# A change to a kernel

A Trainium2 kernel in raw Bass. Each change is traced through the code before it is run; then its result is given, and at the end why.

## The inputs

From the reference program:

~~~python
D_MODEL = 2048
BATCH = 1
SEQ = 256
DEPTH = 1
HEAD_DIM = 64
Q_BLOCK = 128
A_GROUPS = ((128, 1), (512, 4), (2048, 16))
A_HEADS_PER_GROUP = 4
A_HEADS = A_HEADS_PER_GROUP * len(A_GROUPS)
B_HEADS = 8
B_KV_HEADS = 2
B_WINDOW = 128
C_HEADS = 12
C_KV_HEADS = 2
CMP_BLOCK = 32
CMP_STRIDE = 16
CMP_HIDDEN = 256
SLC_BLOCK = 64
SLC_TOPK = 16
C_WINDOW = 512
N_BRANCHES = 3
D_FF = 5632
RMS_EPS = 1e-6
NEG_INF = -1e30
A_OUT = A_HEADS_PER_GROUP * HEAD_DIM
B_OUT = B_HEADS * HEAD_DIM
C_OUT = C_HEADS * HEAD_DIM
A_QKV_COLS = 3 * A_HEADS * HEAD_DIM
B_Q_COLS = B_HEADS * HEAD_DIM
B_KV_COLS = 2 * B_KV_HEADS * HEAD_DIM
C_Q_COLS = C_HEADS * HEAD_DIM
C_KV_COLS = 6 * C_KV_HEADS * HEAD_DIM
C_GATE_COLS = 3 * C_HEADS
GATE_COLS = N_BRANCHES * D_MODEL
IN_COLS = A_QKV_COLS + B_Q_COLS + B_KV_COLS + C_Q_COLS + C_KV_COLS + C_GATE_COLS + GATE_COLS
DEPTH_2 = 2
GRID_W = 64
D_MIX = D_MODEL
N_MIXERS = 4
D_GROUP = D_MIX // N_MIXERS
N_NA_HEADS = D_GROUP // HEAD_DIM
def setup_inputs(seed=0):
    out = dict(first_inputs(seed))
    for name, value in second_inputs(seed + 1).items():
        if name != "x":
            out[name + "_2"] = value
    return out
def setup_inputs(seed=0):
    import zlib
    import numpy as np
    out = dict(_drawn_inputs(seed))
    spreads = {}
    factors = {'qk_gain': 3.149,
     'sinks': 8.0,
     'cmp_pos': 8.0,
     'ffn2_norm': 2.83,
     'norm_g_2': 8.0,
     'b_ada_2': 7.006,
     'na_rel_bias_2': 8.0,
     'conv_b_2': 8.0,
     'conv_ln_g_2': 8.0,
     'conv_ln_b_2': 8.0,
     'final_g_2': 5.523}
    for name, (base, spread) in spreads.items():
        noise = np.random.default_rng([zlib.crc32(name.encode()), seed]).standard_normal(out[name].shape)
        drawn = base * np.exp(spread * noise) if base else spread * noise
        out[name] = __import__('jax').numpy.asarray(drawn.astype(out[name].dtype))
    for name, factor in factors.items():
        out[name] = (out[name] * factor).astype(out[name].dtype)
    return out
~~~

## The kernel

This version passes the check below. Parts that the changes do not touch are left out, as marked.

~~~python
from contextlib import ExitStack
from math import prod
import numpy as np
import concourse.bass as bass
from concourse import mybir
F32 = mybir.dt.float32
F32R = mybir.dt.float32r
ALU = mybir.AluOpType
ACT = mybir.ActivationFunctionType
AXX = mybir.AxisListType.X
P = 128
S = 256
TT = S // P
D = 2048
DC = D // P
FF = 5632
FC = FF // P
DH = 64
EPS = 1e-6
W2 = 2 * P
KC = 4
SLAB = KC * W2
RING = 4
SPLIT_FFN, SPLIT_MIX = 4, 3
WN, WK = 512, 2
DOWN = FC // WK
NCMP, CMP_STRIDE, CMP_END = 15, 16, 31
TAPS = 31
SHIFT = 16
SQUARE = 32
GU_GROUPS, DOWN_GROUPS = FF // WN, D // WN
GU_SLABS = 16 * GU_GROUPS
FFN_SLABS, FFN_GROUPS = GU_SLABS + DOWN * DOWN_GROUPS, GU_GROUPS + DOWN_GROUPS
PROJ, GATES, BRANCH, OUTG = 18, 24, 24, D // WN
BR_SLABS = 4 + 8 + 16
MIX_SLABS = 4 * PROJ + 4 + 8 + 4 * GATES + BR_SLABS + 8 * OUTG
MIX_GROUPS = PROJ + 1 + GATES + BRANCH + OUTG
PIECE = 26
LAY_SLABS, LAY_GROUPS = 4 * PIECE + 4 + 8 * OUTG, PIECE + 4 + OUTG
S_F1, S_MIX = 0, FFN_SLABS
S_F2 = S_MIX + MIX_SLABS
S_LAY = [S_F2 + FFN_SLABS, S_F2 + FFN_SLABS + LAY_SLABS]
S_END = S_LAY[1] + LAY_SLABS
G_F1, G_MIX = 0, FFN_GROUPS
G_F2 = G_MIX + MIX_GROUPS
G_LAY = [G_F2 + FFN_GROUPS, G_F2 + FFN_GROUPS + LAY_GROUPS]
G_END = G_LAY[1] + LAY_GROUPS
X_READY = [G_F1, G_MIX, G_F2, G_LAY[0], G_LAY[1], G_END]
def bank_pairs():
    pairs = []
    for first, groups, ups in ((G_F1, FFN_GROUPS, GU_GROUPS), (G_MIX, MIX_GROUPS, 0), (G_F2, FFN_GROUPS, GU_GROUPS),
                               (G_LAY[0], LAY_GROUPS, 0), (G_LAY[1], LAY_GROUPS, 0)):
        start = 1 - pairs[-1] if pairs else 0
        pairs += [1 - start] * ups + [(start + i) % 2 for i in range(groups - ups)]
# ... lines 55 to 67 stand in the diff
def proj_at(p):
    return S_MIX + 4 * p + 2 * min(max(p - CMP_P0, 0), CMP_STEPS)
S_CG = proj_at(PROJ)
S_GATES = S_CG + 4
NORMED = {1: (0, 2, 0), 2: (2, 2, 0), 3: (4, 2, 0), 4: (6, 2, 1), 5: (8, 2, 1), 6: (10, 2, 1),
          10: (12, 2, 2), 11: (14, 2, 2), 12: (16, 1, 3), 13: (17, 2, 4), 14: (19, 2, 4), 15: (21, 2, 4),
          16: (23, 1, 5), 17: (24, 1, 5)}
VALUES = {7: (0, 2), 8: (2, 2), 9: (4, 2), 12: (6, 1), 16: (7, 1), 17: (8, 1)}
CMP_GROUP = 0
LAST_OF = ((0, 6, 9), (4, 12, 12), (12, 17, 17))
HEADS_AT = {6: 0, 10: 1, 14: 2, 18: 3, 22: 4}
A_COLS, B_Q, C_Q, C_KV = 2304, 2304, 3072, 3840
CGATE0, GATE0 = 4608, 4644
NEG = 1e33
def slopes(n):
    return [float(v) for v in np.float32(2.0) ** (np.float32(-8.0) * np.arange(1, n + 1, dtype=np.float32) / np.float32(n))]
SL_A, SL_B, SL_C = slopes(12), slopes(8), slopes(12)
HALF = S // 2 + 1
CONST, _at = {}, 0
for _name, _w in (("ident", P), ("ones", P), ("blocks", P), ("eps", 1),
                  ("dist", 5 * S), ("cdist", 2 * NCMP), ("cmask", 2 * NCMP),
                  ("cos", S), ("sin", S), ("dpos", 2 * S), ("dneg", 2 * S),
                  ("dft", 2 * P), ("dcos", 2 * HALF), ("dsin", 2 * HALF), ("wmask", DH)):
    CONST[_name] = (_at, _at + _w)
    _at += _w
CONST_COLS = _at
PIECES = (10, 11, 2, 3, 4, 6, 7, 8, 0, 1, 5, 9, 12)
OUT_ORDER = ((0, 0, 4), (1, 0, 4), (0, 4, 8), (1, 4, 8), (2, 0, 8), (3, 0, 8))
OUT_DONE = (12, 16, 24, 32)
GATE_AT = (5, 9, 21, 29)
BASE_END, MIX_END = CONST["eps"][1], CONST["cmask"][1]
def constant_table():
    c = np.zeros((P, CONST_COLS), np.float32)
    def put(name, value):
        a, b = CONST[name]
        c[:value.shape[0], a:b] = value
    p = np.arange(P)
    put("ident", np.eye(P))
    put("ones", np.ones((P, P)))
    put("blocks", (p[:, None] // DH == p[None, :] // DH).astype(float))
    put("eps", np.full((P, 1), EPS))
    t = np.arange(S)
    d = t[:, None] - t[None, :]
    def tiles(keep, dist=d):
        m = np.where(keep, dist, NEG)
        return m[P:, :]
    put("dist", np.concatenate([tiles((d >= 0) & (d <= 128)), tiles((d >= 0) & (d % 4 == 0)),
                                tiles((d >= 0) & (d % 16 == 0)), tiles((d >= 0) & (d <= 127)),
                                tiles(d >= 0)], axis=1))
    dc = t[:, None] - (CMP_STRIDE * np.arange(NCMP) + CMP_END)[None, :]
    put("cdist", np.concatenate([np.where(dc >= 0, dc, NEG)[:P], np.where(dc >= 0, dc, NEG)[P:]], 1))
    put("cmask", np.concatenate([(dc >= 0)[:P], (dc >= 0)[P:]], 1).astype(float))
    half = DH // 2
    inv = np.float32(10000.0) ** (-np.arange(half, dtype=np.float32) / np.float32(half))
    ang = (t.astype(np.float32)[:, None] * inv[None, :]).astype(np.float64)
    put("cos", np.cos(ang).T[p % half])
    put("sin", np.sin(ang).T[p % half] * np.where(p % DH < half, -1.0, 1.0)[:, None])
    dts = (t[None, :] - t[:, None]).astype(float)
    put("dpos", np.concatenate([np.maximum(dts, 0)[:P], np.maximum(dts, 0)[P:]], 1))
    put("dneg", np.concatenate([np.maximum(-dts, 0)[:P], np.maximum(-dts, 0)[P:]], 1))
    a = 2 * np.pi * np.outer(p, p) / P
    put("dft", np.concatenate([np.cos(a), np.sin(a)], 1))
    a = 2 * np.pi * (np.outer(t, t) % S) / S
    n = 1 / np.sqrt(S * P)
    put("dcos", np.concatenate([n * np.cos(a)[:P, :HALF], n * np.cos(a)[P:, :HALF]], 1))
    put("dsin", np.concatenate([-n * np.sin(a)[:P, :HALF], -n * np.sin(a)[P:, :HALF]], 1))
    col = p % DH
    start = np.clip(col - 8, 0, DH - 16)
    kc = np.arange(DH)
    put("wmask", np.where((kc[None] >= start[:, None]) & (kc[None] < start[:, None] + 16), 0.0, -1e30))
    return c
PARAM_TILES = [
    [("ffn1_norm", 16)],
    [("mix_norm", 16), ("ffn2_norm", 16), ("cmp_pos", 32), ("qk_gain", 6), ("norm_g_2", 32)],
    [("b_ada_2", 96), ("c_2", 16)],
    [("conv_w_2a", 124)], [("conv_w_2b", 124)],
    [("conv_b_2", 8), ("conv_ln_g_2", 8), ("conv_ln_b_2", 8)],
]
PCOL, _at = {}, 0
for _tile in PARAM_TILES:
# ... lines 148 to 153 left out
SILU = AT + 2 * FC * S
ADA_RING = SILU + 2 * WN
ADA_ACC = ADA_RING + 2 * SLAB
# ... lines 157 to 185 left out
UN = max(DIST + MIX_END - BASE_END, ADA_ACC + 2 * WN)
# ... lines 187 to 191 left out
assert YRS + S <= LATE_AT and FINAL_B + D <= CT and DIAG + 2 * WN <= UPAD
# ... lines 193 to 206 left out
def build(nc, a, out, const, marks, final):
    ctx = ExitStack()
    with ctx:
# ... lines 210 to 225 left out
        ssq = sb("ssq", [P, 2, TT, 4])
# ... lines 227 to 253 left out
        ada_split = over("ada_split", [P, 2, WN], F32R, u_at + ADA_ACC)
# ... lines 255 to 257 left out
        ps = ctx.enter_context(nc.psum_tensor("ps", [P, 8, 512], F32))
        def u(start, *shape):
            v = U[0:shape[0], start:start + prod(shape[1:])]
            if len(shape) == 3:
                v = v.rearrange("p (a b) -> p a b", a=shape[1])
            if len(shape) == 4:
                v = v.rearrange("p (a b c) -> p a b c", a=shape[1], b=shape[2])
            return v
# ... lines 266 to 301 left out
        ada_step, ada_load, ada_red = sem("ada_step"), sem("ada_load"), sem("ada_red")
        ada_split_done, ada_picked = sem("ada_split_done"), sem("ada_picked")
# ... lines 304 to 336 left out
        def wide_slabs(w, col, k0=0, k1=DC // WK):
            for k in range(k0, k1):
                n = len(slabs)
                wide.append(n)
                slabs.append([(stage_view(n, WK, WN), rows(w, k * WK, WK)[:, :, col:col + WN])])
        def ffn_slabs(w_gu, w_down):
            for j in range(GU_GROUPS):
                wide_slabs(w_gu, j * WN)
                wide_slabs(w_gu, FF + j * WN)
            for g in range(DOWN_GROUPS):
                wide_slabs(w_down, g * WN, 0, DOWN)
        def stream():
# ... lines 349 to 374 left out
            for p in range(OUTG):
                wide_slabs(a["w_out"][0], p * WN)
            ffn_slabs(a["ffn2_w_gu"][0], a["ffn2_w_down"][0])
            for l in range(2):
# ... lines 379 to 386 left out
                for p, q0, q1 in OUT_ORDER:
                    wide_slabs(a["w_out_2"][l], p * WN, q0, q1)
# ... lines 389 to 403 left out
        nth, nth_pool, nth_vec, slot, before, _user, _k = {}, {}, {}, {}, {}, {}, 0
# ... lines 405 to 433 left out
        def slab_part(n, which, width=SLAB):
# ... lines 435 to 549 left out
        def _(sp):
# ... lines 551 to 555 left out
            def load_ada(f, m):
# ... lines 557 to 561 left out
                sp.dma_start(u(ADA_RING, P, 2, WK, WN)[:, m % 2], w[:, k * WK:(k + 1) * WK, b * WN:(b + 1) * WN]
# ... lines 563 to 576 left out
            for b in range(4):
                cols = slice(b * WN, (b + 1) * WN)
# ... lines 579 to 622 left out
        def _(pool):
# ... lines 624 to 627 left out
            for n in range(S_END):
                if n == S_MIX + 8:
                    pool.wait_ge(slab_done, S_MIX)
                    pool.wait_ge(ada_red, ADA_GROUPS)
# ... lines 632 to 634 left out
                if n == S_LAY[0] + 3:
                    pool.wait_ge(slab_done, S_LAY[0])
                    pool.wait_ge(ada_red, 2 * ADA_GROUPS)
# ... lines 638 to 656 left out
        def _(pe):
# ... lines 658 to 722 left out
            def wide_passes(pair, n, stationary, first, last):
                w = [slab_part(n, i).rearrange("p (c w) -> p c w", c=WK) for i in range(2)]
                pe.wait_ge(hi_done, nth[n])
                for kk in range(WK):
# ... lines 727 to 731 left out
                for kk in range(WK):
                    for T in range(TT):
                        ins = mm(ps[:, 2 * pair + T, :], stationary(kk, 0)[:, T * P:(T + 1) * P], w[1][:, kk, :],
                                 start=False, stop=last and kk == WK - 1)
                ins.then_inc(slab_done, 1)
            def last_passes(pair, n, stationary, r):
                w = [slab_part(n, i).rearrange("p (c w) -> p c w", c=WK) for i in range(2)]
                pe.wait_ge(hi_done, nth[n])
                for T in range(TT):
                    for kk in range(WK):
# ... lines 742 to 745 left out
                    for kk in range(WK):
                        ins = mm(ps[:, 2 * pair + T, :], stationary(kk, 0)[:, T * P:(T + 1) * P], w[1][:, kk, :],
                                 start=False, stop=kk == WK - 1)
# ... lines 749 to 760 left out
            def turn(r, b, src, T):
                for c in range(4):
                    at = b * WN + c * P
# ... lines 764 to 772 left out
            def ada_reduce(f, b):
                if f + b == 0:
                    pe.wait_ge(*act_out.after("ones"))
                pe.wait_ge(ada_split_done, ADA_GROUPS * f + b + 1)
                if ADA_GROUPS * f + b > 0:
                    pe.wait_ge(ada_picked, ADA_GROUPS * f + b)
                for i in range(2):
                    last = mm(ps[:, 4, :], ones_r[:, :], ada_split[:, i, :], start=i == 0, stop=i == 1)
                last.then_inc(ada_red, 1)
            def ffn(f, s0, g0, r):
                def between(i):
                    for b in range(ADA_GROUPS):
                        if ADA_AT[8 * b + 7] + ADA_SUM == i:
                            ada_reduce(f, b)
                for j in range(GU_GROUPS):
                    for side in range(2):
# ... lines 789 to 792 left out
                        for q in range(8):
# ... lines 794 to 796 left out
                            wide_passes(PAIR[g0] if side else gate_acc(f), n, lambda kk, i, q=q: hx[:, i, WK * q + kk, :], q == 0, q == 7)
# ... lines 798 to 804 left out
                s1, g1 = s0 + GU_SLABS, g0 + GU_GROUPS
                for d in range(DOWN_GROUPS):
# ... lines 807 to 811 left out
                    for q in range(DOWN):
                        n = s1 + DOWN * d + q
                        if d == 0 and q == DOWN - 2:
                            pe.wait_ge(act_lo, GU_GROUPS * (f + 1))
                        act_ = lambda kk, i, q=q: ats[:, i, (WK * q + kk) * S:(WK * q + kk + 1) * S]
                        if (d, q) == (DOWN_GROUPS - 1, DOWN - 1):
                            last_passes(PAIR[g1 + d], n, act_, r + 1)
                        else:
                            wide_passes(PAIR[g1 + d], n, act_, q == 0, q == DOWN - 1)
# ... lines 821 to 1028 left out
            for p in range(OUTG):
                pe.wait_ge(evacuated, g + p - 1)
                for q in range(8):
                    if p == 0:
                        pe.wait_ge(*merged_ready.after(q))
                    merged_ = lambda kk, i, q=q: msp[:, i, WK * q + kk, :]
# ... lines 1035 to 1040 left out
            for l in range(2):
# ... lines 1042 to 1095 left out
                        last.then_inc(*pe_out.mark("fp", l, c))
                    if p == 21:
                        pe.wait_ge(*vec_out.after("ysum", l))
                        mm(ps[:, 1, 0:S], ones, yrs, start=True, stop=True).then_inc(*pe_out.mark("mean", l))
                    if p == 23:
                        pe.wait_ge(*vec_out.after("qsum", l))
                        mm(ps[:, 1, 0:S], ones, yrs, start=True, stop=True).then_inc(*pe_out.mark("var", l))
                g, n = g0 + PIECE, s0 + 4 * PIECE
                def head_norms():
                    for c in range(2):
                        pe.wait_ge(*act_out.after("rsq", l, c))
                        mm(ps[:, 6 + c, :], blocks, u(LSQ + 512 * c, P, 512), start=True, stop=True).then_inc(*pe_out.mark("rstat", l, c))
                def square_product(k, moving):
                    pe.wait_ge(*slab_loaded(n + k))
                    pe.wait_ge(evacuated, g + k - 1)
                    for c in range(2):
                        for j in range(4):
                            last = mm(acc(g + k)[:, c * S:(c + 1) * S], stage_view(n + k, KC, W2)[:, j, c * P:(c + 1) * P],
                                      moving[:, j, :], start=j == 0, stop=j == 3)
                    last.then_inc(slab_done, 1)
                pe.wait_ge(*vec_out.after("fy", l, 3))
                square_product(0, fx)
                head_norms()
                square_product(1, fx)
                pe.wait_ge(*act_out.after("csilu", l))
                square_product(2, cy)
                square_product(3, cy)
                g, n = g + 4, n + 4
                for p, q0, q1 in OUT_ORDER:
                    if q0 == 0:
                        pe.wait_ge(evacuated, g + p - 1)
                    for q in range(q0, q1):
                        if p == 0 and q in (0, 4, 6):
                            pe.wait_ge(*h_ready.after("cat", l, {0: 0, 4: 1, 6: 2}[q]))
                        cat = lambda kk, i, q=q: hx[:, i, WK * q + kk, :]
                        if (p, q) == (OUTG - 1, 7):
                            last_passes(PAIR[g + p], n, cat, 4 + l)
                        else:
                            wide_passes(PAIR[g + p], n, cat, q == 0, q == 7)
                        n += 1
                        if q == 3:
                            pe.wait_ge(*vec_out.after("diag", l, p))
                            if p > 1:
                                pe.wait_ge(*act_out.after("gate_b", l, p - 2))
                            mm(ps[:, 6 + p % 2, :], ones, u(DIAGS[p % 2], P, WN), start=True, stop=True
                               ).then_inc(*pe_out.mark("gate_b", l, p))
        @block.scalar
        def _(act):
            fn = nc.scalar.activation
            def chained(ins, *key):
                ins.then_inc(*act_out.mark(*key))
                act.wait_ge(*act_out.after(*key))
            act.dma_start(base[:, 0:P], const[:, 0:P]).then_inc(ident_in, 16)
            for b in range(4):
                cols = slice(b * WN, (b + 1) * WN)
                act.dma_start(x[:, 1, cols], a["x"][0, P:2 * P, cols]).then_inc(x_in[b], 16)
                if b == 0:
                    act.dma_start(rowbuf[0:16, 0, :], by_rows(a["ffn1_norm"][0])).then_inc(gain_in, 16)
            act.dma_start(base[:, P:BASE_END], const[:, P:BASE_END]).then_inc(const_in, 16)
            nc.scalar.preload_act_table_set("silu_and_others")
            cursor = [0]
            def rounded_part(n):
                return fn(slab_part(n, 0, size(n)), stage[:, n % RING, 0:size(n)], ACT.Copy)
            def round_upto(n):
                while cursor[0] <= min(n, len(slabs) - 1):
                    m = cursor[0]
                    if m not in plain:
                        act.wait_ge(*slab_loaded(m))
                        if before[m] is not None:
                            act.wait_ge(slab_done, before[m] + 1)
                        rounded_part(m).then_inc(hi_done, 1)
                    cursor[0] += 1
            square_n = [0]
            def squares(r, b):
                if b == 3:
                    nc.scalar.preload_act_table_set("sqrt_and_others")
                for T in range(TT):
                    if r > 0 and b == 3 and T == 0:
                        act.wait_ge(*x_half.after(r))
                    elif r > 0:
# ... lines 1176 to 1182 stand in the diff
                act.wait_ge(*mean_done.after(r))
                fn(root[:, r % 2, :], meansq[:, r % 2, :], ACT.Sqrt, bias=eps, scale=1.0 / D).then_inc(*root_done.mark(r))
            def round_h(r, b, gain):
                act.wait_ge(*(block_turned if by_blocks(r, b) else turned).after(r, b))
                for c in range(4):
                    m = 4 * b + c
                    last = fn(hx[:, 0, m, :], turned_x(r, b, c), ACT.Identity, scale=gain[:, m:m + 1])
                    if c % 2:
                        last.then_inc(*rounded.mark(r, b, c // 2))
            def gain_h(r, b, gain, shift):
                act.wait_ge(*turned.after(r, b))
                if b > 1:
                    act.wait_ge(*h_ready.after(r, b - 2))
                for c in range(4):
                    m = 4 * b + c
                    last = fn(shifted(b)[:, c, :], turn_bank(r, b, c // 2)[:, c % 2, :], ACT.Identity, scale=gain[:, m:m + 1],
                              bias=shift[:, m:m + 1])
                    if c % 2:
                        last.then_inc(*gained.mark(r, b, c // 2))
            def silu(f, j, s0, r):
                act.wait_ge(slab_done, s0 + 16 * j + 8)
                act.wait_ge(*rstd_ready.after(r))
                if f + j > 0:
                    act.wait_ge(act_turned, GU_GROUPS * f + j)
                for T in range(TT):
                    last = fn(u(SILU, P, TT, WN)[:, T, :], ps[:, 2 * gate_acc(f) + T, :], ACT.Silu, scale=rstd[:, r, T:T + 1])
                last.then_inc(silu_done, 1)
            def round_act(f, j):
                act.wait_ge(act_turned, GU_GROUPS * f + j + 1)
                for k in range(2):
                    fn(ats[:, 0, (4 * j + 2 * k) * S:(4 * j + 2 * k + 2) * S], ps[:, 6 + k, :], ACT.Copy).then_inc(act_hi, 1)
            def late_params():
                act.wait_ge(small_in, SMALL)
                fn(lgt[:, 0, :], logit[:, :, :].rearrange("p a b -> p (a b)"), ACT.Abs).then_inc(*act_out.mark("labs"))
                act.wait_ge(*act_out.after("labs"))
                fn(lgt[:, 1, :], lgt[:, 0, :], ACT.Exp, scale=-1.0).then_inc(*act_out.mark("lexp"))
                act.wait_ge(*vec_out.after("par", 2))
                fn(cact[:, :], pcol("c_2", 0, DC), ACT.Silu).then_inc(*act_out.mark("cact"))
            def ffn_act(f, s0, g0, r):
                for j in range(GU_GROUPS):
                    for q in range(16):
                        round_upto(s0 + 16 * j + q)
                        if j > 0 and q == 10:
                            round_act(f, j - 1)
                        if (f, j) == (0, 0) and q in (4, 5):
                            act.wait_ge(*h_ready.after(0, 3))
                            squares(0, 2 * (q - 4))
                            squares(0, 2 * (q - 4) + 1)
                        if (f, j, q) == (1, 0, 5):
                            squares(2, 3)
                        if (f, j, q) == (1, 0, 7):
                            rstd_of(2)
                        if (f, j, q) == (0, 0, 8):
                            act.wait_ge(const_in, 16)
                            fn(ones_r[:, :], ones, ACT.Copy).then_inc(*act_out.mark("ones"))
                            rstd_of(0)
                        if q == 11:
                            silu(f, j, s0, r)
                        if (f, j, q) == (0, 0, 15):
                            late_params()
                for i in range(DOWN * DOWN_GROUPS):
                    round_upto(s0 + GU_SLABS + i)
                    if i == 10:
                        round_act(f, GU_GROUPS - 1)
                    if i >= DOWN and i % DOWN == 6:
                        squares(r + 1, i // DOWN - 1)
                    if f == 0 and i >= DOWN and i % DOWN == 10:
                        round_h(1, i // DOWN - 1, pcol("mix_norm", 0, DC))
            act.wait_ge(*vec_out.after("par", 0))
            for b in range(4):
                if b > 1:
                    round_upto(S_F1 + b)
                round_h(0, b, pcol("ffn1_norm", 0, DC))
                round_upto(S_F1 + b)
            ffn_act(0, S_F1, G_F1, 0)
            round_upto(S_MIX + 2)
            squares(1, 3)
            rstd_of(1)
            round_h(1, 3, pcol("mix_norm", 0, DC))
            for p in range(PROJ + 1):
                round_upto(proj_at(p + 1) + 2)
                if p < PROJ and p in NORMED:
# ... lines 1265 to 1269 left out
                    fn(u(SQ + (p % 2) * 512, P, n, S), qk[:, c0:c0 + n, :], ACT.Square).then_inc(*act_out.mark("psq", p))
# ... lines 1271 to 1301 left out
                if p == CMP_P0 + CMP_STEPS + 2:
                    act.wait_ge(*pe_out.after("kcvc"))
                    fn(vc[0:NCMP, :, :], ps[0:NCMP, 6, 128:256].rearrange("p (g d) -> p g d", g=2), ACT.Copy).then_inc(*act_out.mark("vc"))
                    fn(kcs[:, 0, :], ps[:, 6, 64:64 + NCMP], ACT.Square).then_inc(*act_out.mark("kcsq"))
            gg, sA = G_MIX + PROJ, S_GATES
            def exps(un):
                act.wait_ge(*biased.after(un["key"]))
                T = un["T"]
                for i, (col, n) in enumerate(un["softmax"]):
                    last = fn(un["E"][:, col:col + n], un["E"][:, col:col + n], ACT.Exp, bias=negmax[:, T, i:i + 1],
                              accum_out=den[:, T, i:i + 1])
# ... lines 1313 to 1364 left out
            for l in range(2):
# ... lines 1366 to 1374 left out
                for p in range(PIECE + 1):
# ... lines 1376 to 1383 left out
                    if 10 <= p < 18:
                        hh, e = p - 10, p % 2
                        act.wait_ge(*biased.after("na", l, hh))
                        for i in range(TT):
                            cols = na_e[:, e, i * S:(i + 1) * S]
                            last = fn(cols, cols, ACT.Exp, bias=negmax[:, e, i:i + 1], accum_out=den[:, e, i:i + 1])
# ... lines 1390 to 1412 left out
                    if p == 22:
                        act.wait_ge(*vec_out.after("centred", l))
                        fn(u(LSQ, P, 1024), u(CY, P, 1024), ACT.Square).then_inc(*act_out.mark("ysq", l))
# ... lines 1416 to 1429 left out
                for c in range(2):
                    fn(u(LSQ + 512 * c, P, 512), u(CT + (4 + 2 * c) * S, P, 512), ACT.Square).then_inc(*act_out.mark("rsq", l, c))
# ... lines 1432 to 1444 left out
                for i in range(8 * OUTG):
                    round_upto(n + min(i + 4, 8 * OUTG - 1))
                    for p in range(OUTG):
                        if i == GATE_AT[p]:
                            act.wait_ge(*pe_out.after("gate_b", l, p))
                            fn(u(GATE_B, P, D)[:, p * WN:(p + 1) * WN], ps[:, 6 + p % 2, :], ACT.Copy).then_inc(*act_out.mark("gate_b", l, p))
# ... lines 1451 to 1463 left out
        @block.vector
        def _(dve):
            v = nc.vector
            def chained(ins, *key):
                ins.then_inc(*vec_out.mark(*key))
                dve.wait_ge(*vec_out.after(*key))
            def mean(r):
                dve.wait_ge(*squared.after(8 * r + 7))
                v.reduce_sum(meansq[:, r % 2, :], ssq[:, r % 2, :, :], AXX).then_inc(*mean_done.mark(r))
            def rstd_of(r):
                first, step, half = newton[:, 0, :], newton[:, 1, :], newton[:, 2, :]
                dve.wait_ge(*mean_done.after(r))
                chained(v.tensor_scalar(half, meansq[:, r % 2, :], -0.5 / D, -0.5 * EPS, ALU.mult, ALU.add), "half", r)
                dve.wait_ge(*root_done.after(r))
                chained(v.reciprocal(first, root[:, r % 2, :]), "inverse", r)
                chained(v.tensor_tensor(step, first, first, ALU.mult), "square", r)
                chained(v.tensor_tensor(step, step, half, ALU.mult), "step", r)
                v.scalar_tensor_tensor(rstd[:, r, :], step, 1.5, first, ALU.add, ALU.mult).then_inc(*rstd_ready.mark(r))
            def rest_h(r, b, gain):
                for half in range(2):
                    dve.wait_ge(*rounded.after(r, b, half))
                    m = 4 * b + 2 * half
                    for c in range(2):
                        last = v.scalar_tensor_tensor(hx[:, 1, m + c, :], turned_x(r, b, 2 * half + c), gain[:, m + c:m + c + 1],
                                                      hx[:, 0, m + c, :].bitcast(F32), ALU.mult, ALU.subtract)
                last.then_inc(*h_ready.mark(r, b))
            def turn_block(r, b, a):
                tokens, cols = slice(a * SQUARE, (a + 1) * SQUARE), slice(b * WN, (b + 1) * WN)
                src = x[tokens, :, cols].rearrange("p t (c w) -> p t c w", c=4)
                dst = h_plain[:, 1, 4 * b:4 * b + 4, :].rearrange("p c (t s) -> p t c s", t=TT)
                if a == 0:
                    dve.wait_ge(evacuated, X_READY[r] - 3 + b)
                for k in range(P // SQUARE):
                    part = slice(k * SQUARE, (k + 1) * SQUARE)
                    last = v.transpose(dst[part, :, :, tokens], src[:, :, :, part])
                if a == P // SQUARE - 1:
                    last.then_inc(*block_turned.mark(r, b))
            def split_h(r, b):
                for half in range(2):
                    m = 4 * b + 2 * half
                    dve.wait_ge(*gained.after(r, b, half))
                    v.tensor_copy(hx[:, 0, m:m + 2, :], shifted(b)[:, 2 * half:2 * half + 2, :]).then_inc(*h_rounded.mark(r, b, half))
                dve.wait_ge(*h_rounded.after(r, b, 1))
                v.tensor_tensor(hx[:, 1, 4 * b:4 * b + 4, :], shifted(b), hx[:, 0, 4 * b:4 * b + 4, :].bitcast(F32), ALU.subtract
                                ).then_inc(*h_ready.mark(r, b))
            def scale_x(r, b):
                for T in range(TT):
                    cols = slice(b * WN, (b + 1) * WN)
                    v.tensor_scalar(y[:, T, cols], x[:, T, cols], rstd[:, r, T:T + 1], None, ALU.mult).then_inc(*scaled.mark(r, b, T))
            def norm_mix():
                mean(1)
                rstd_of(1)
                dve.wait_ge(*rstd_ready.after(1))
                for T in range(TT):
                    last = v.tensor_scalar(u(LN, P, TT, P)[:, T, :], ident, rstd[:, 1, T:T + 1], None, ALU.mult)
                last.then_inc(*vec_out.mark("rdiag"))
                v.tensor_scalar(half_rstd[:, :], rstd[:, 1, :], 0.5, None, ALU.mult).then_inc(*vec_out.mark("half_rstd"))
                rest_h(1, 3, pcol("mix_norm", 0, DC))
                dve.wait_ge(*pe_out.after("rstd_b"))
                chained(v.tensor_copy(rstd_b[:, :], ps[:, 5, 0:S]), "rstd_b")
            def by_token(n):
                return rstd_b[:, :].unsqueeze(1).broadcast_to([P, n, S])
            def norm_layer(l):
                r, s0 = 3 + l, S_LAY[l]
                mean(r)
                rstd_of(r)
                dve.wait_ge(*rstd_ready.after(r))
                for b in range(3):
                    scale_x(r, b)
                split_h(r, 0)
                scale_x(r, 3)
                slab_lo(s0 + 2)
                split_h(r, 1)
                split_h(r, 2)
                slab_lo(s0 + 3)
                split_h(r, 3)
            def slab_lo(n):
                if n in by_vector:
                    dve.wait_ge(hi_done, nth[n])
                    v.tensor_tensor(slab_part(n, 1), stage[:, n % RING, :], slab_part(n, 0).bitcast(F32), ALU.subtract).then_inc(lo_vec, 1)
            def ada(f, m):
# ... lines 1545 to 1552 stand in the diff
                    dve.wait_ge(ada_load, ADA_LOADS * f + m)
                    ins = v.scalar_tensor_tensor(total, w[:, 0, :], cact[:, 2 * k:2 * k + 1], total, ALU.mult, ALU.add)
                ins.then_inc(ada_step, 1)
# ... lines 1556 to 1561 stand in the diff
            def ada_pick(f, b):
                dve.wait_ge(ada_red, ADA_GROUPS * f + b + 1)
                spread = ps[:, 4, :].rearrange("p (c w) -> p c w", c=4)
                eye = ident.unsqueeze(1).broadcast_to([P, 4, P])
                chained(v.tensor_tensor(spread, spread, eye, ALU.mult), "ada_eye", f, b)
                v.reduce_sum(mod[:, f, 4 * b:4 * b + 4], spread, AXX).then_inc(ada_picked, 1)
            def late_params():
                dve.wait_ge(*pt_done.after(len(PARAM_TILES) - 1))
                for t in range(1, len(PARAM_TILES)):
                    chained(params(t), "par", t)
                for q in (0, 2, 4):
                    last = v.tensor_scalar(pcol("qk_gain", q), pcol("qk_gain", q), DH ** -0.5, None, ALU.mult)
                last.then_inc(*vec_out.mark("gains"))
            def ffn_vec(f, s0, g0, r):
                def gated(j):
                    at = GU_GROUPS * f + j
                    dve.wait_ge(slab_done, s0 + 16 * j + 16)
                    dve.wait_ge(silu_done, at + 1)
                    sil = u(SILU, P, TT, WN)
                    for T in range(TT):
                        last = v.scalar_tensor_tensor(sil[:, T, :], acc2(g0)[:, T, :], rstd[:, r, T:T + 1], sil[:, T, :], ALU.mult, ALU.mult)
                    last.then_inc(evacuated, 1)
                def turn_act(j, a):
                    rows = slice(a * SQUARE, (a + 1) * SQUARE)
                    src = u(SILU, P, TT, WN).rearrange("p t (c w) -> p t c w", c=4)
                    dst = ps[:, 6:8, :].rearrange("p k (c t s) -> p t (k c) s", c=2, t=TT)
                    if a == 0:
                        dve.wait_ge(evacuated, g0 + j + 1)
                    for b in range(P // SQUARE):
                        turned_rows = slice(b * SQUARE, (b + 1) * SQUARE)
                        last = v.transpose(dst[turned_rows, :, :, rows], src[rows, :, :, turned_rows])
                    if a == P // SQUARE - 1:
                        last.then_inc(act_turned, 1)
                def rest_act(j):
                    at = GU_GROUPS * f + j
                    for k in range(2):
                        part = slice((4 * j + 2 * k) * S, (4 * j + 2 * k + 2) * S)
                        dve.wait_ge(act_hi, 2 * at + k + 1)
                        last = v.tensor_tensor(ats[:, 1, part], ps[:, 6 + k, :], ats[:, 0, part].bitcast(F32), ALU.subtract)
                    last.then_inc(act_lo, 1)
                def between(i):
                    if f == 0 or i not in (1, 3):
                        slab_lo(s0 + i)
                    for b in range(ADA_GROUPS):
                        if ADA_AT[8 * b + 7] + ADA_PICK == i:
                            ada_pick(f, b)
                    for m in range(ADA_LOADS):
                        if ADA_AT[m] == i:
                            ada(f, m)
                def residual(d):
                    xs, sums = x[:, :, d * WN:(d + 1) * WN], acc2(g0 + GU_GROUPS + d)
                    if d < DOWN_GROUPS - 1:
                        dve.wait_ge(slab_done, s0 + GU_SLABS + DOWN * (d + 1))
                        v.scalar_tensor_tensor(xs, sums, 0.5, xs, ALU.mult, ALU.add).then_inc(evacuated, 1)
                    else:
                        dve.wait_ge(*token_half.after(r + 1))
                        v.scalar_tensor_tensor(xs[:, 0], sums[:, 0], 0.5, xs[:, 0], ALU.mult, ALU.add).then_inc(*x_half.mark(r + 1))
                        dve.wait_ge(slab_done, s0 + GU_SLABS + DOWN * (d + 1))
                        v.scalar_tensor_tensor(xs[:, 1], sums[:, 1], 0.5, xs[:, 1], ALU.mult, ALU.add).then_inc(evacuated, 1)
                for j in range(GU_GROUPS):
                    for q in range(16):
                        if j > 0 and q == 3:
                            gated(j - 1)
                        between(16 * j + q)
                        if j > 0 and 4 <= q < 8:
                            turn_act(j - 1, q - 4)
                        if j > 0 and q == 11:
                            rest_act(j - 1)
                        if (j, q) == (0, 7):
                            mean(r)
                        if (j, q) == (0, 9):
                            rstd_of(r)
                        if (f, j, q) == (0, 0, 13):
                            late_params()
                        if (f, j, q) == (0, 1, 1):
                            dve.wait_ge(*act_out.after("cact"))
                        if f == 0 and 2 <= j < 7 and q == 1:
                            log_sigmoid(j - 2)
                for i in range(DOWN * DOWN_GROUPS):
                    if i == 3:
                        gated(GU_GROUPS - 1)
                    between(GU_SLABS + i)
# ... lines 1644 to 1647 left out
                    if i >= DOWN and i % DOWN == 3:
                        residual(i // DOWN - 1)
                    if f == 0 and i >= DOWN and 4 <= i % DOWN < 8:
                        turn_block(1, i // DOWN - 1, i % DOWN - 4)
                    if f == 0 and i >= DOWN and i % DOWN == 11:
                        rest_h(1, i // DOWN - 1, pcol("mix_norm", 0, DC))
                modulation(f)
                residual(DOWN_GROUPS - 1)
            def modulation(f):
                dve.wait_ge(ada_picked, ADA_GROUPS * (f + 1))
# ... lines 1658 to 1842 left out
            for p in range(OUTG + 1):
# ... lines 1844 to 1846 left out
                if p > 0:
                    X, sums = x[:, :, (p - 1) * WN:p * WN], acc2(g + p - 1)
# ... lines 1849 to 1872 left out
            for l in range(2):
# ... lines 1874 to 2088 left out
                def residual(p):
                    dve.wait_ge(*act_out.after("gate_b", l, p))
                    cols = slice(p * WN, (p + 1) * WN)
# ... lines 2092 to 2094 left out
                    for T in parts:
                        dve.wait_ge(*(token_half.after(4 + l) if halves and T.start == 0 else (slab_done, n + OUT_DONE[p])))
                        sums = acc2(g + p)[:, T, :]
                        chained(v.tensor_tensor(sums, sums, gate.broadcast_to([P, T.stop - T.start, WN]), ALU.mult), "ogate", l, p, T.start)
                        v.tensor_tensor(x[:, T, cols], x[:, T, cols], sums, ALU.add).then_inc(
                            *(x_half.mark(4 + l) if halves and T.start == 0 else (evacuated, 1)))
                    if l == 1:
                        dve.wait_ge(final_in, 16)
                        for T in parts:
# ... lines 2104 to 2106 left out
                            last = v.tensor_tensor(u(RES, P, TT, D)[:, T, cols], x[:, T, cols],
                                                   u(FINAL_B, P, 1, D)[:, :, cols].broadcast_to([P, T.stop - T.start, WN]), ALU.mult)
# ... lines 2109 to 2148 left out
~~~

## The check

Each version is built for the chip and then run in the instruction-level simulator with its race detector on. The run must end, and the outputs must be finite and agree with the reference within bounds. A version can fail by a data race, a semaphore race, a deadlock, NaN or inf, wrong values, a read of memory that it has not written, or a refusal by the build. The simulator fills memory that was never written with NaN and refuses most reads of bytes that still belong to an earlier tile. The race detector takes semaphore waits and drains, with what follows from them, as order. Queue order serves between TensorE's matmuls and transposes, except in the row-tile case below; on another engine it does not order a compute instruction's write after an earlier compute instruction's read, whatever the distance. It also counts as data races, when nothing orders them, two engines on one PSUM bank and 32-partition quadrant, reads included; two matmuls from different row tiles of one tiling mode into one bank and quadrant; and two Pool instructions in which different Q7 cores both read or both write the same 16 partitions, the cores being counted from each operand's start partition. A wait on an engine's compute instruction covers its earlier compute instructions. Most reads of SBUF or PSUM bytes last written under another tensor's name are refused, padding included.

## Change 1, to the kernel above

~~~diff
--- before.py
+++ after.py
@@ -55,13 +55,13 @@
     return pairs
 PAIR = bank_pairs()
 ADA_GROUPS, ADA_LOADS = 12, 96
-ADA_SUM, ADA_PICK = 1, 2
+ADA_SUM, ADA_PICK = 2, 7
 ADA_EARLY = 64
 def ada_places():
     free = [i for i in range(25, GU_SLABS) if i % 16 not in range(3, 9)]
     early = [free[m * len(free) // ADA_EARLY] for m in range(ADA_EARLY)]
     late = ADA_LOADS - ADA_EARLY
-    return early + [GU_SLABS + 9 + m * (DOWN * DOWN_GROUPS - 20) // late for m in range(late)]
+    return early + [GU_SLABS + 9 + m * (DOWN * DOWN_GROUPS - 24) // late for m in range(late)]
 ADA_AT = ada_places()
 PCOLS = (15, *range(15), 16, 17)
 CMP_P0, CMP_STEPS = 3, 4
@@ -1176,7 +1176,7 @@
                         act.wait_ge(evacuated, X_READY[r] - 3 + b)
                     if square_n[0]:
                         act.wait_ge(*squared.after(square_n[0] - 1))
-                    fn(ps[:, 5, :], x[:, T, b * WN:(b + 1) * WN], ACT.Square, accum_out=ssq[:, r % 2, T, b:b + 1]
+                    fn(ps[:, 7 if r in (1, 3) and b < 3 else 5, :], x[:, T, b * WN:(b + 1) * WN], ACT.Square, accum_out=ssq[:, r % 2, T, b:b + 1]
                        ).then_inc(*squared.mark(square_n[0]))
                     square_n[0] += 1
             def rstd_of(r):
@@ -1545,8 +1545,8 @@
                 b, k = m // 8, m % 8
                 dve.wait_ge(ada_in[m % 2], 16 * ((ADA_LOADS * f + m) // 2 + 1))
                 if k == 0 and ADA_GROUPS * f + b >= 1:
-                    dve.wait_ge(ada_red, ADA_GROUPS * f + b)
-                w, total = u(ADA_RING, P, 2, WK, WN)[:, m % 2], u(ADA_ACC + WN, P, WN)
+                    dve.wait_ge(ada_split_done, ADA_GROUPS * f + b)
+                w, total = u(ADA_RING, P, 2, WK, WN)[:, m % 2], ps[:, 5, :]
                 if k == 0:
                     ins = v.tensor_scalar(total, w[:, 0, :], cact[:, 0:1], None, ALU.mult)
                 else:
@@ -1556,6 +1556,8 @@
                 dve.wait_ge(ada_step, ADA_LOADS * f + m + 1)
                 v.scalar_tensor_tensor(total, w[:, 1, :], cact[:, 2 * k + 1:2 * k + 2], total, ALU.mult, ALU.add).then_inc(ada_load, 1)
                 if k == 7:
+                    if ADA_GROUPS * f + b >= 1:
+                        dve.wait_ge(ada_red, ADA_GROUPS * f + b)
                     dve.wait_ge(ada_load, ADA_LOADS * f + m + 1)
                     chained(v.tensor_copy(ada_split[:, 0, :], total), "ada_hi", f, b)
                     v.tensor_tensor(ada_split[:, 1, :], total, ada_split[:, 0, :].bitcast(F32), ALU.subtract).then_inc(ada_split_done, 1)
~~~

### Trace

1. Hunks, in order.
 - ADA_SUM goes from 1 to 2 and ADA_PICK from 2 to 7; the late `ADA_AT` places use 24 instead of 20.
 - `squares` writes its scratch to bank 7 for r in (1, 3) with b < 3, otherwise to bank 5.
 - `ada` moves `total` from U (ADA_ACC + WN) to `ps[:, 5, :]`; the k == 0 wait moves from `ada_red` to `ada_split_done`.
 - At k == 7 a wait on `ada_red` is added before `ada_split` is written.

2. Places. GU_SLABS = 176, DOWN = 22, 88 down slabs, so i runs 0..263. `free` has 7 + 90 = 97 entries, and early place m is `free[97*m//64]`: first 25, with a group of 8 spanning about 19 slabs. Late: 176 + 9 + 64*m//32 = 185, 187, ..., 247. The last pick is at 254 and the last sum at 249, both below 264. `modulation(f)` comes after the loop, so all 12 picks precede its wait for `ADA_GROUPS * (f + 1)`. PE's calls of `between` are left out; +2 reaches only indices of the range 0..263.

3. Is the new operand legal? `scalar_tensor_tensor(total, w, cact, total)` has w and the pointer scalar in SBUF and one PSUM tensor input. The output is fp32 in PSUM. The Trainium skill's PSUM page allows one PSUM tensor input and 4-byte writes on VectorE. Both the copy and the subtraction read one PSUM operand. 512 fp32 fill one bank exactly.

4. Order on `total`. k = 0 writes it; the second operation waits `ada_step` >= 96f + m + 1; the next m waits `ada_load` >= 96f + m; the copy waits m + 1; the subtraction follows the chained copy and raises `ada_split_done`. The next group's k = 0 overwrites `total` after `ada_split_done` >= 12f + b, which counts exactly the previous subtractions. Group f = 1, b = 0 waits 12; the very first needs none.

5. Order on `ada_split`. Could group b overwrite it while PE reads group b-1? The copy now follows `ada_red` >= 12f + b, raised by PE's second matmul of the preceding group. Previously `total` shared bytes with `ada_split[:, 1]`; now only the `ada_split` name writes both halves before PE reads them.

6. Can that wait deadlock? DVE at `ADA_AT[8b+7]` needs PE past `ADA_AT[8b-1] + 2`, at least 14 slabs earlier. PE there needs split b-1, made at `ADA_AT[8b-1]`, and pick b-2, made at least 9 slabs earlier still. PE's need for `gated(j-1)` at slab 16j+8 is met at DVE index 16j+3. None of these lies beyond DVE's waiting point. For late groups, 16 apart, pick at +7 comes before the next split. No cycle.

7. Who else touches bank 5 while `total` lives there, i = 25 to 247? `squares(0, *)` runs at q 4 and 5 of j = 0, `squares(2, 3)` at q = 5. DVE's `mean(r)` at q = 7 waits `squared.after(8 * r + 7)`, before i = 25. The down-phase squares r = 1 and 3, b = 0..2, leave for bank 7. `squares(r+1, 3)` returns to bank 5, but its T = 0 waits `x_half`, which DVE raises after `modulation(f)`, so after every read of `total`. `rstd_b` in bank 5 follows "rdiag", later still. Earlier PE use, such as turned x, is closed by the h_ready chain into `slab_done`, which `gated(0)` waits for at i = 19. PE's down products use `PAIR`, banks 0 to 3, and the sum uses bank 4.

8. Bank 7 as scratch. `turn_act`, `round_act` and `rest_act` use banks 6 and 7 up to the last gate group. `squares(1, 0)` is at i = 28 and waits `evacuated` >= 15 - 3 = 12, which is `residual(0)`. Where does the last `rest_act` stand? Its line is left out, but PE waits `act_lo` for all 11 groups at d = 0, q = 20, and `residual(0)` waits for slab 22 of the down product, so it precedes. ACT's own earlier read is covered: `act_hi` to DVE, then `evacuated` back to ACT. Successive squares wait on `squared`.

9. After bank 7: `squares(r+1, 2)` is at down index 72. Any PE turn after the last slab follows `hi_done` for later slabs, raised by ACT after those squares. For r = 3, layer turns follow `mean(3)`, which waits for all squares. The `turn` banks themselves are left out, but both chains cover any bank.

10. Values: the arithmetic, operands and order of sums stay the same; the scratch square output is never read, and `accum_out` is unchanged. `ada_pick` at +7 still reads bank 4 before the next sum, which waits `ada_picked`.

11. Weighing. No fault was found on the printed lines. The riskiest new access is bank 5 as a long-lived accumulator beside ACT's squares; `mean(r)` closes its start, the bank 7 choice its middle, and `x_half` after `modulation(f)` its end. The forecast is a pass.

Verdict before the run: it passes the check (chance of passing: 87 in 100).

### Result

The version passed the check. It also gave the right result on a Trainium2 chip.

## Why change 1 passed

A near version failed with a data race:

~~~text
RaceCondition: Single-core race (core 0)
WRITE(U_52) without proper synchronization with prior op WRITE(ada_split_54) which is DVE instruction #109, but this WRITE is only synchronized with DVE instructions through #108.
Prior Instruction I-29383 : DVE TensorTensor wait:S[vector_results]>=17 out=[dt.float32r@ada_split_54_set+512:[[1024, 128], [1, 512]]] in=[dt.float32@U_52_set+28160:[[28672, 128], [1, 512]], dt.float32@ada_split_54_set:[[1024, 128], [1, 512]]] op=AluOpType.subtract  update:S[ada_split_done]++1
[cut]
~~~

From that version to this one:

~~~diff
--- before.py
+++ after.py
@@ -1177,5 +1177,5 @@
                     if square_n[0]:
                         act.wait_ge(*squared.after(square_n[0] - 1))
-                    fn(ps[:, 5, :], x[:, T, b * WN:(b + 1) * WN], ACT.Square, accum_out=ssq[:, r % 2, T, b:b + 1]
+                    fn(ps[:, 7 if r in (1, 3) and b < 3 else 5, :], x[:, T, b * WN:(b + 1) * WN], ACT.Square, accum_out=ssq[:, r % 2, T, b:b + 1]
                        ).then_inc(*squared.mark(square_n[0]))
                     square_n[0] += 1
@@ -1545,5 +1545,7 @@
                 b, k = m // 8, m % 8
                 dve.wait_ge(ada_in[m % 2], 16 * ((ADA_LOADS * f + m) // 2 + 1))
-                w, total = u(ADA_RING, P, 2, WK, WN)[:, m % 2], u(ADA_ACC + WN, P, WN)
+                if k == 0 and ADA_GROUPS * f + b >= 1:
+                    dve.wait_ge(ada_split_done, ADA_GROUPS * f + b)
+                w, total = u(ADA_RING, P, 2, WK, WN)[:, m % 2], ps[:, 5, :]
                 if k == 0:
                     ins = v.tensor_scalar(total, w[:, 0, :], cact[:, 0:1], None, ALU.mult)
~~~

The place most easily broken is the start of each new group, where `ada` at k == 0 overwrites `total`. The preceding group's last instruction, the subtraction into `ada_split[:, 1, :]`, may not be done.

In this version `total` is `ps[:, 5, :]`, and the k == 0 write first waits `ada_split_done` >= `ADA_GROUPS * f + b`. That semaphore is raised by this very subtraction, so both its read of `total` and its write are covered. PE's later read of `ada_split` does not touch bank 5. The copy at k == 7 waits for `ada_red` before it rewrites `ada_split`.

The near version kept `total` at `u(ADA_ACC + WN, P, WN)`, the same bytes as `ada_split[:, 1]`, and at k == 0 waited only for `ada_in`, not for the subtraction. The message names DVE #109, the `subtract` that writes the second half of `ada_split` and raises `ada_split_done`; the write to `U_52`, likely the next group's first `tensor_scalar`, was ordered only through #108. The rule is the checker's: a vector instruction's place in the queue does not order these two writes, a semaphore wait or a drain must. In the kernel before the change, the k == 0 wait on `ada_red` protected the shared bytes: PE raises it after waiting `ada_split_done`.

The trace in hindsight. The forecast was right. Steps 4 and 5 decided it: step 4 found the `ada_split_done` wait that covers the preceding subtraction, and step 5 saw that `total` no longer shares bytes with `ada_split[:, 1]`, the pair in the near version's message. The places recount: 97 free entries, late places 185 to 247, last pick 254. Step 2 on PE's `between` calls, step 6 on PE's wait for `gated`, and steps 8 and 9 on `rest_act` and the turn banks rested in part on left-out lines; step 7 also did not check `gate_acc`. The pass settles for the simulator that none of these broke the run, and the chip gave the right result.

To carry over. When a wait is moved to later in an accumulate-and-split loop, check that the first write of the next round still waits for the last instruction that read or wrote those bytes, under any overlapping name. Moving the accumulator out of the shared bytes removes the need to wait for the split's reader there, but not for the instruction that reads the accumulator.
